# A change to a kernel

A Trainium2 kernel in raw Bass. Each change is traced through the code before it is run; then its result is given, and at the end why.

## The inputs

From the reference program:

~~~python
D_MODEL = 1024
BATCH = 1
SEQ = 256
DEPTH = 2
N_EVEN = (DEPTH + 1) // 2
N_ODD = DEPTH // 2
EPS = 1e-6
ROPE_THETA = 10000.0
D_FF = -(-(8 * D_MODEL) // (3 * 256)) * 256
CONV_WIDTH = D_MODEL // 2
POOL_WIDTH = D_MODEL - CONV_WIDTH
POOL_WINDOWS = (2, 4, 8, 16)
POOL_GROUP = POOL_WIDTH // len(POOL_WINDOWS)
SHORT_CONV_K = 3
EVEN_IN = 3 * CONV_WIDTH + POOL_WIDTH
HEAD_DIM = 64
NSA_WIDTH = D_MODEL // 2
NSA_HEADS = NSA_WIDTH // HEAD_DIM
NSA_KV_GROUPS = 2
GROUP_SIZE = NSA_HEADS // NSA_KV_GROUPS
KV_WIDTH = NSA_KV_GROUPS * HEAD_DIM
CMP_BLOCK = 32
CMP_STRIDE = 16
CMP_HIDDEN = 4 * HEAD_DIM
SEL_BLOCK = 64
N_SELECT = 8
WINDOW = 512
Q_BLOCK = 128
FORCE_SCORE = 1e4
NEG = -1e30
TINY = 1e-30
CONF_WIDTH = D_MODEL - NSA_WIDTH
CONF_K = 31
ODD_PARTS = (NSA_WIDTH, KV_WIDTH, KV_WIDTH, KV_WIDTH, KV_WIDTH, KV_WIDTH, KV_WIDTH,
             3 * NSA_HEADS, 2 * CONF_WIDTH)
ODD_IN = sum(ODD_PARTS)
DEPTH_2 = 1
W_BR = D_MODEL // 2
N_BRANCH = 3
MOBA_BLOCK = 256
def setup_inputs(seed=0):
    out = dict(first_inputs(seed))
    for name, value in second_inputs(seed + 1).items():
        if name != "x":
            out[name + "_2"] = value
    return out
def setup_inputs(seed=0):
    import zlib
    import numpy as np
    out = dict(_drawn_inputs(seed))
    spreads = {}
    factors = {'q_norm': 8.0,
     'k_norm': 8.0,
     'cmp_pos': 5.177,
     'conf_dw_b': 6.494,
     'conf_ln_g': 5.13,
     'conf_ln_b': 8.0,
     'ln_g_2': 8.0,
     'qk_g_2': 8.0,
     'sinks_2': 59.579,
     'rel_bias_2': 3.526}
    for name, (base, spread) in spreads.items():
        noise = np.random.default_rng([zlib.crc32(name.encode()), seed]).standard_normal(out[name].shape)
        drawn = base * np.exp(spread * noise) if base else spread * noise
        out[name] = jnp.asarray(drawn.astype(out[name].dtype))
    for name, factor in factors.items():
        out[name] = (out[name] * factor).astype(out[name].dtype)
    return out
~~~

## The kernel

This version passes the check below. Parts that the changes do not touch are left out, as marked.

~~~python
from contextlib import ExitStack
import numpy as np
import concourse.bass as bass
from concourse import mybir
F32 = mybir.dt.float32
F32R = mybir.dt.float32r
ALU = mybir.AluOpType
ACT = mybir.ActivationFunctionType
AX = mybir.AxisListType
P = 128
T = 256
NT = T // P
D = 1024
KC = D // P
FF = 2816
HD = 64
EPS = 1e-6
NEG = -1e30
TINY = 1e-30
CW = 512
CC = CW // P
WINDOWS = (2, 4, 8, 16)
CONF_K = 31
# ... lines 24 to 32 left out
FSTEPS = FF // FFC
# ... lines 34 to 36 left out
def constants():
    t = np.arange(T)
    inv = (1.0 / (np.float32(10000.0) ** (np.arange(0, HD, 2, dtype=np.float32) / np.float32(HD)))).astype(np.float32)
    ang = t.astype(np.float32)[:, None] * inv[None, :]
    cnt = np.stack([np.minimum(t + 1, w) for w in WINDOWS]).astype(np.float32)
    dist = 255 - np.arange(DREL)
    d0 = np.maximum(dist, 0)
    large = 16 + (np.log(np.maximum(d0, 1).astype(np.float32) / np.float32(16))
                  / np.float32(np.log(2048 / 16)) * 16).astype(np.int32)
    bucket = np.where(d0 < 16, d0, np.minimum(large, N_BUCKETS - 1))
    onehot = (bucket[None, :] == np.arange(N_BUCKETS)[:, None]).astype(np.float32)
    ok = dist >= 0
    rows = [ok] * 8 + [ok & (dist <= 128)] * 8 + [ok & (dist % 4 == 0)] * 8 + [ok & (dist % 16 == 0)] * 8 \
# ... lines 50 to 56 stand in the diff
        "c_ident": np.eye(P, dtype=np.float32),
        "c_cos": np.concatenate([np.cos(ang), np.cos(ang)], 1).astype(np.float32),
        "c_sin": np.concatenate([np.sin(ang), -np.sin(ang)], 1).astype(np.float32),
# ... lines 60 to 66 stand in the diff
def tile_list(a):
    def feature(w, c0):
        return w.rearrange("(k p) n -> p k n", p=P)[:, :, c0:c0 + 256]
    def token(w, c0, half):
        return w.rearrange("(k p) n -> p k n", p=P)[:, 4 * half:4 * half + 4, c0:c0 + 512]
# ... lines 72 to 74 left out
    mix0 = [feature(w, c) for c in (1536, 1792, 512, 1024, 0, 768, 1280, 256)]
    mix0 += [rows(a["w_out_even"][0], r) for r in (2, 3, 0, 1)]
    w = a["w_in_odd"][0]
# ... lines 78 to 87 stand in the diff
PE_TAPS = 28
DMA_RING = 1024
def build(nc, a, out):
    ctx = ExitStack()
    with ctx:
        def sb(name, shape, dt=F32):
            return ctx.enter_context(nc.sbuf_tensor(name + "_sb", shape, dt))
        def sem(name):
            return ctx.enter_context(nc.semaphore(name))
# ... lines 97 to 100 left out
        hhi = sb("hhi", [P, KC, T], F32R)
        hlo = sb("hlo", [P, KC, T], F32R)
# ... lines 103 to 110 left out
        gwhi = sb("gwhi", [P, KC, 24], F32R)
        gwlo = sb("gwlo", [P, KC, 24], F32R)
        ident = sb("ident", [P, P])
# ... lines 114 to 129 left out
        ps = ctx.enter_context(nc.psum_tensor("ps", [P, 8, 512], F32))
# ... lines 131 to 133 left out
            def carve(*shape):
                n = int(np.prod(shape))
                part = scratch[:, at[0]:at[0] + n]
                at[0] += n
                assert at[0] <= SCRATCH, at[0]
                if len(shape) > 1:
                    names = "abcd"[:len(shape)]
                    part = part.rearrange(f"p ({' '.join(names)}) -> p {' '.join(names)}",
                                          **{c: m for c, m in zip(names, shape)})
                return part
# ... lines 144 to 146 left out
        carve = carver()
# ... lines 148 to 153 left out
        carve = carver(XN)
# ... lines 155 to 163 left out
        vrow2 = carve(P)[0:CONF_K * CC, :]
# ... lines 165 to 167 left out
        relmask = carve(DREL)[0:H_TOT]
        relrow = scratch[0:H_TOT, SCRATCH - DREL:SCRATCH]
        carve = carver()
# ... lines 171 to 177 stand in the diff
        dsq = th.rearrange("p a b t -> p (a b) t")
        zp = carve(CC, T + CONF_K - 1)
        zc = carve(CC, T)
        rstd = carve(T)
        uk = carve(NT, 6, 2, HD)
# ... lines 183 to 212 left out
        carve = carver()
# ... lines 214 to 222 left out
        macc = carve(KC, T)
# ... lines 224 to 226 left out
        brT = rb
        mt = scratch[:, 0:CC * T].rearrange("p (c t) -> p c t", c=CC)
        carve = carver(SCRATCH - 8 * T)
# ... lines 230 to 242 stand in the diff
        tile_landed = [sem(f"tile_landed{r}") for r in range(RAW)]
        hi_ready, lo_ready, tile_used = sem("hi_ready"), sem("lo_ready"), sem("tile_used")
        x_landed, consts_landed = sem("x_landed"), sem("consts_landed")
# ... lines 246 to 270 left out
        s_ready, s_shifted, p_ready, pT_ready, pT_copied, pv_done, o_copied = (
            sem("s_ready"), sem("s_shifted"), sem("p_ready"), sem("pT_ready"), sem("pT_copied"),
            sem("pv_done"), sem("o_copied"))
        m1_early, m1_late, zpad_set, g_hi, g_lo, gate_tanh, gate_ready = (
            sem("m1_early"), sem("m1_late"), sem("zpad_set"), sem("g_hi"), sem("g_lo"), sem("gate_tanh"),
            sem("gate_ready"))
        th_ready, z_ready, conf_step, u_copied, u_squared, u_summed, u_mean, u_root = (
            sem("th_ready"), sem("z_ready"), sem("conf_step"), sem("u_copied"), sem("u_squared"),
# ... lines 279 to 284 stand in the diff
        kv_twice, rot_ready, roped, kc_roped, kc_heads_T, u_scaled = (
            sem("kv_twice"), sem("rot_ready"), sem("roped"), sem("kc_roped"), sem("kc_heads_T"), sem("u_scaled"))
        qk_lo, kcT_lo, kc_zero, turn_hi, turned = (
# ... lines 288 to 301 left out
        mix0, mix1 = tile_list(a)
        N_MIX0 = 0
        N_FFN0 = N_MIX0 + len(mix0)
        N_MIX1 = N_FFN0 + 3 * FSTEPS
# ... lines 306 to 308 left out
        def split_hi(act, n0, i=0):
            if isinstance(i, int) and n0 + 6 * i >= total_tiles:
                return
            act.wait_ge(tile_landed[n0 % RAW], i * (16 * 6 // RAW) + 16 * (n0 // RAW + 1))
            if not isinstance(i, int) or n0 + 6 * i >= SPLIT:
                act.wait_ge(tile_used, i * 6 + (n0 - SPLIT + 1))
            nc.scalar.activation(whi[:, n0 % SPLIT, :], raw[:, n0 % RAW, :], ACT.Copy).then_inc(hi_ready, 1)
        def split_lo(dve, n0, i=0):
            if isinstance(i, int) and n0 + 6 * i >= total_tiles:
                return
            dve.wait_ge(hi_ready, i * 6 + (n0 + 1))
            nc.vector.tensor_tensor(wlo[:, n0 % SPLIT, :], raw[:, n0 % RAW, :],
                                    whi[:, n0 % SPLIT, :].bitcast(F32), ALU.subtract).then_inc(lo_ready, 1)
        def load_tile(sp, n0, src, i=0):
            if not isinstance(i, int) or n0 + 6 * i >= RAW:
                sp.wait_ge(lo_ready, i * 6 + (n0 - RAW + 1))
            sp.dma_start(raw[:, n0 % RAW, :].rearrange("p (k n) -> p k n", k=src.shape[1]),
                         src).then_inc(tile_landed[n0 % RAW], 16)
        def product(dst, l_hi, l_lo, r_hi, r_lo, first, last):
            nc.tensor.matmul(dst, l_hi, r_hi, start=first, stop=False)
            nc.tensor.matmul(dst, l_hi, r_lo, start=False, stop=False)
            return nc.tensor.matmul(dst, l_lo, r_hi, start=False, stop=last)
        def w_parts(n, k):
            s = n % SPLIT
            return (whi[:, s, :].rearrange("p (k n) -> p k n", k=k), wlo[:, s, :].rearrange("p (k n) -> p k n", k=k))
        def wait_h(pe, e, k, bank=0):
            pe.wait_ge(h_lo, KC * e + max(k + 1, 2 * (bank - 4) + 2))
        def mm_feature(n, bank, norm=None):
            nc.tensor.wait_ge(lo_ready, n + 1)
            hi, lo = w_parts(n, KC)
            for f in range(2):
                for k in range(KC):
                    c = slice(f * P, f * P + P)
                    if f == 0 and norm is not None:
                        wait_h(nc.tensor, norm, k, bank)
# ... lines 344 to 349 stand in the diff
                for h in range(2):
                    for k in range(2):
                        tok, c = slice(i * P, i * P + P), slice(h * 512, h * 512 + 512)
                        mm = product(ps[:, bank + 2 * i + h, :], lhs_hi[:, k0 + k, tok], lhs_lo[:, k0 + k, tok],
                                     hi[:, k, c], lo[:, k, c], first and k == 0, last and k == 1)
# ... lines 355 to 357 left out
        def norm_act(act, e, v0):
# ... lines 359 to 368 left out
            nc.scalar.activation(xn[:, 1, :], x[:, 1, 0:D], ACT.Copy, scale=sinv[:, 1:2]).then_inc(xn1_ready, 1)
            for k in range(KC):
# ... lines 371 to 373 left out
                nc.scalar.activation(hhi[:, k, :], ps[:, 4 + k // 2, (k % 2) * T:(k % 2 + 1) * T], ACT.Copy,
                                     scale=vec[:, v0 + k:v0 + k + 1]).then_inc(h_hi, 1)
# ... lines 376 to 380 left out
        def norm_dve(dve, e, v0):
            dve.wait_ge(rms_inv, NT * e + 1)
            nc.vector.tensor_scalar(xn[:, 0, :], x[:, 0, 0:D], sinv[:, 0:1], None, ALU.mult).then_inc(xn_ready, 1)
            if e == 0:
# ... lines 385 to 388 left out
                nc.vector.tensor_copy(dwv[:, :, :].rearrange("p k c -> p (k c)"),
                                      ps[:, 1, 0:CONF_K * CC]).then_inc(vec_ready, 1)
# ... lines 391 to 393 left out
            for k in range(KC):
                dve.wait_ge(h_hi, KC * e + k // 2 * 2 + 2)
                nc.vector.scalar_tensor_tensor(hlo[:, k, :], ps[:, 4 + k // 2, (k % 2) * T:(k % 2 + 1) * T],
                                               vec[:, v0 + k:v0 + k + 1], hhi[:, k, :].bitcast(F32),
                                               ALU.mult, ALU.subtract).then_inc(h_lo, 1)
# ... lines 399 to 406 left out
        def add_x(dve, e, last_tile, bank=0):
# ... lines 408 to 469 left out
        def ffn_pe(pe, l, n):
# ... lines 471 to 476 left out
            def step(c, i):
# ... lines 478 to 480 left out
                for t, bank in ((g, b), (g + 1, b + 1)):
                    pe.wait_ge(lo_ready, i * 6 + (t + 1))
                    hi, lo = w_parts(t, KC)
# ... lines 484 to 529 left out
        def pair_shift(dve, jobs, p0, p):
            n = p0 + p
            for e in range(2):
                qh, ql, kh, kl, bias, v, g, col = jobs[2 * p + e]
                w, j = len(v) * P, col
                dve.wait_ge(s_ready, 2 * n + e + 1)
# ... lines 536 to 546 left out
        def pair_copy_act(act, jobs, p0, p, b0=2, step=1):
# ... lines 548 to 551 left out
            nc.scalar.activation(pT[:, n % 2, :, :].rearrange("p j q -> p (j q)")[:, 0:w],
                                 ps[:, b0 + step * (n % 2), 0:w], ACT.Copy).then_inc(pT_copied, 1)
        def pair_exp(act, jobs, p0, p):
            n = p0 + p
            for e in range(2):
                qh, ql, kh, kl, bias, v, g, col = jobs[2 * p + e]
                w, j = len(v) * P, col
                act.wait_ge(s_shifted, 2 * n + e + 1)
                row = pr[:, 2 * (n % 2) + e, 0:w]
                nc.scalar.activation(row, row, ACT.Exp, scale=-1.0, bias=nmax[:, g, j:j + 1],
                                     accum_out=psum_[:, g, j:j + 1]).then_inc(p_ready, 1)
        def pair_s1(pe, p):
            if p >= 2:
                pe.wait_ge(pT_copied, p - 1)
# ... lines 566 to 575 stand in the diff
            dve.wait_ge(s_ready, 2 * p + 2)
            nc.vector.tensor_reduce(nmax[:, g, col:col + 5:4], ps[:, b:b + 2, 0:w], AX.X,
                                    ALU.min).then_inc(s_shifted, 2)
        def pair_exp1(act, p):
# ... lines 580 to 582 left out
            for e in range(2):
                qh, ql, kh, kl, bias, v, g, col = jobs1[2 * p + e]
# ... lines 585 to 588 left out
        def group_out(act, g, dst, src=lambda bank: bank):
            act.wait_ge(pv_done, 4 * g + 4)
            nc.scalar.activation(dst, src(ps[:, O_BANK, :]), ACT.Copy).then_inc(o_copied, 1)
# ... lines 592 to 607 left out
        for i in range(NT):
            for br in range(2):
                for c in range(4):
                    for e in range(2):
                        half = slice(e * HD, e * HD + HD)
# ... lines 613 to 630 stand in the diff
            for t in range(2):
                for half in range(2):
                    n = TOK + 2 * t + half
                    pe.wait_ge(lo_ready, n + 1)
                    hi, lo = w_parts(n, 4)
                    for i in range(NT):
                        tok = slice(i * P, (i + 1) * P)
                        for k in range(4):
                            mm = product(ps[:, 4 + 2 * t + i, :], hhi[:, 4 * half + k, tok],
                                         hlo[:, 4 * half + k, tok], hi[:, k, :], lo[:, k, :],
                                         half == 0 and k == 0, half == 1 and k == 3)
                    mm.then_inc(tile_used, 1)
            n = TOK + 4
            pe.wait_ge(lo_ready, n + 1)
            pe.wait_ge(g_lo, 1)
            hi, lo = w_parts(n, KC)
            for i in range(NT):
# ... lines 648 to 651 left out
                for k in range(KC):
                    mm = product(ps[:, 2 + i, 0:256], hhi[:, k, tok], hlo[:, k, tok], hi[:, k, :],
                                 lo[:, k, :], k == 0, k == KC - 1)
            mm.then_inc(tile_used, 1)
            pe.wait_ge(kc_roped, 2)
            pe.wait_ge(kv_twice, 3)
            for i in range(NT):
                for c in range(4):
                    at = (c % 2) * T + i * P
                    mm = nc.tensor.transpose(ps[:, 6 + c // 2, at:at + P],
                                             twice[:, i, c // 2, c % 2, :, :].rearrange("p c d -> p (c d)"),
                                             ident[:, :])
# ... lines 664 to 671 stand in the diff
                    at = (c % 2) * T + i * P
                    mm = nc.tensor.transpose(ps[:, 4 + c // 2, at:at + P], hb[:, i, 4 + 2 * c:6 + 2 * c, :].rearrange("p e d -> p (e d)"),
                                             ident[:, :])
# ... lines 675 to 678 left out
            for i in range(NT):
                for br in range(2):
                    mm = nc.tensor.transpose(ps[:, 2, br * T + i * P:br * T + (i + 1) * P],
# ... lines 682 to 689 left out
            def out_rows(j, k0, first, last):
                n = OUT1 + j
                pe.wait_ge(lo_ready, n + 1)
                mm_rows(n, yhi, ylo, k0, first, last).then_inc(tile_used, 1)
# ... lines 694 to 699 left out
            def cmp_part(row, k0, k1):
                kv, half = row // 2, row % 2
                n = CMP + row
                if k0 == 0:
                    pe.wait_ge(lo_ready, n + 1)
# ... lines 705 to 708 left out
                hi, lo = w_parts(n, KC)
# ... lines 710 to 714 left out
                if k1 == KC:
                    mm.then_inc(tile_used, 1)
            def branches_T(i):
# ... lines 718 to 720 left out
                for c in range(4):
                    mm = nc.tensor.transpose(ps[:, 7, c * P:(c + 1) * P], oacc[:, i, c * P:(c + 1) * P], ident[:, :])
                mm.then_inc(oT_done, 1)
            for m in STEPS1:
                if m in CMP_PART:
                    cmp_part(*CMP_PART[m])
# ... lines 727 to 734 stand in the diff
                        pair_s1(pe, p + 1)
                    if 0 <= p < PAIRS1:
# ... lines 737 to 745 stand in the diff
                if m in HT_STEP:
                    kv = HT_STEP.index(m)
                    pe.wait_ge(hidt_copied, kv + 1)
                    if kv:
                        pe.wait_ge(kc_copied, 1)
                    for hc in range(2):
                        mm = nc.tensor.transpose(ps[:, 7, hc * 32:hc * 32 + 2 * N_CMP], hidt[:, hc * P:(hc + 1) * P],
                                                 ident[0:2 * N_CMP, 0:2 * N_CMP])
# ... lines 754 to 760 stand in the diff
                    for g in range(2):
                        for hc in range(2):
                            mm = nc.tensor.matmul(ps[0:N_CMP, 7, 128 * (kv + 1) + g * HD:128 * (kv + 1) + (g + 1) * HD],
# ... lines 764 to 766 left out
                if m == KCT_STEP:
                    pe.wait_ge(kc_step, 5)
                    pe.wait_ge(hid_copied, 2)
                    nc.tensor.transpose(ps[:, 7, KC_AT:KC_AT + N_CMP], kcn[:, 3, :, :].rearrange("p g d -> p (g d)"),
                                        ident[0:N_CMP, 0:N_CMP]).then_inc(kc_T, 1)
                if m in SC_STEP:
# ... lines 773 to 777 left out
                    for c in range(4):
                        for e in range(2):
                            half = slice(e * HD, e * HD + HD)
# ... lines 781 to 803 left out
            pe.wait_ge(conf_step, 3 * CONF_K)
            pe.wait_ge(conv3_step, CONF_K - PE_TAPS + 1)
# ... lines 806 to 820 left out
        def m1_loads(sp, late):
# ... lines 822 to 826 left out
            early_loads = (
                (gwr[:, :, :], w_gate),
                (gains[:, 0, :], a["q_norm"][0].partition_broadcast(P)),
                (gains[:, 1:3, :], k_norm[0:2].partition_broadcast(P)),
                (rot[:, 0, 0, :, :], a["c_cos"].rearrange("(i p) c -> p i c", p=P)),
# ... lines 832 to 838 stand in the diff
                (cw2[:, 1, :, :], a["cmp_w2"][0, 1].rearrange("(c p) n -> p c n", p=P)))
            for dst, src in late_loads if late else early_loads:
                sp.dma_start(dst, src).then_inc(m1_late if late else m1_early, 16)
        def mix1_act(act):
            act.wait_ge(m1_early, 16 * 5)
            nc.scalar.activation(gwhi[:, :, :], gwr[:, :, :], ACT.Copy).then_inc(g_hi, 1)
            def conf_tanh(pair):
                act.wait_ge(tile_used, CONF[pair][0] + 1)
                nc.scalar.activation(th[:, pair, :, :].rearrange("p f t -> p (f t)"), ps[:, 0, :], ACT.Tanh,
                                     scale=0.5).then_inc(th_ready, 1)
            for t in range(9):
# ... lines 850 to 852 left out
                if t == 3:
                    act.wait_ge(tile_used, TOK + 2)
# ... lines 855 to 857 left out
                if t == 5:
                    act.wait_ge(tile_used, TOK + 4)
                    for i in range(NT):
                        nc.scalar.activation(uk[:, i, 0:4, :, :].rearrange("p a g d -> p (a g d)"),
                                             ps[:, 6 + i, :], ACT.Copy).then_inc(u_copied, 1)
                if t == 6:
                    act.wait_ge(tile_used, TOK + 5)
                    for i in range(NT):
                        nc.scalar.activation(uk[:, i, 4:6, :, :].rearrange("p a g d -> p (a g d)"),
                                             ps[:, 2 + i, 0:256], ACT.Copy).then_inc(u_copied, 1)
                    for i in range(NT):
                        act.wait_ge(u_copied, 3 + i)
                        nc.scalar.activation(ksq[:, i, :, :].rearrange("p (b g) d -> p b g d", b=2),
                                             uk[:, i, 2::2, :, :], ACT.Square).then_inc(u_squared, 1)
                        nc.scalar.activation(gth[:, i, :], ps[:, 2 + i, 256:280], ACT.Tanh,
                                             scale=0.5).then_inc(gate_tanh, 1)
                if t == 7:
                    act.wait_ge(kc_heads_T, 1)
                    for b in range(2):
                        for c in range(2):
                            nc.scalar.activation(tok2[0:HD, b, c, :], ps[0:HD, 6 + b, c * T:(c + 1) * T],
                                                 ACT.Copy).then_inc(tok_ready, 1)
                            nc.scalar.activation(tok2[HD:P, b, c, 0:T - 1], ps[HD:P, 6 + b, c * T + 1:(c + 1) * T],
                                                 ACT.Copy).then_inc(tok_ready, 1)
                    conf_tanh(1)
            def flat_copy(kv):
                act.wait_ge(flat_ready, kv + 1)
                nc.scalar.activation(flat_part(yhi, kv), flat[:, kv, :, :], ACT.Copy).then_inc(flat_hi, 1)
# ... lines 886 to 888 left out
            for b in range(2):
                nc.scalar.activation(qkh[:, 0, 0, 2 * b:2 * b + 2, :].rearrange("p c t -> p (c t)"), ps[:, 4 + b, :],
                                     ACT.Copy, scale=-HD ** -0.5).then_inc(qT_ready, 1)
# ... lines 892 to 911 stand in the diff
                    nc.scalar.activation(hidt, ps[0:2 * N_CMP, 6, 0:T], ACT.Copy).then_inc(hidt_copied, 1)
                if m in GELU_STEP:
                    kv = GELU_STEP.index(m)
                    act.wait_ge(hid_T, kv + 1)
                    nc.scalar.activation(hid[:, 0, :, :],
                                         ps[:, 7, 0:64].rearrange("p (c n) -> p c n", c=2)[:, :, 0:2 * N_CMP],
                                         ACT.Copy).then_inc(hid_copied, 1)
                if m in TANH_STEP:
                    kv = TANH_STEP.index(m)
                    act.wait_ge(gelu_step, 5 * kv + 3)
                    nc.scalar.activation(hid[:, 3, :, :], hid[:, 3, :, :], ACT.Tanh,
                                         scale=0.7978845608028654).then_inc(gelu_tanh, 1)
                if m == W2_STEP[0] + 1:
                    act.wait_ge(w2_done, 1)
                    nc.scalar.activation(kcn[:, 0, :, :], ps[0:N_CMP, 7, 128:256].rearrange("p (g d) -> p g d", g=2),
                                         ACT.Copy).then_inc(kc_copied, 1)
                if m == W2_STEP[1] + 1:
                    act.wait_ge(w2_done, 2)
                    nc.scalar.activation(vcs[:, :, :], ps[0:N_CMP, 7, 256:384].rearrange("p (g d) -> p g d", g=2),
                                         ACT.Copy).then_inc(kc_copied, 1)
                if m == KCT_STEP:
                    act.wait_ge(kc_T, 1)
                    act.wait_ge(kc_zero, 2)
                    nc.scalar.activation(kcTh[:, 0:N_CMP], ps[:, 7, KC_AT:KC_AT + N_CMP],
                                         ACT.Copy).then_inc(kcT_ready, 1)
# ... lines 937 to 940 left out
                if m in PCT_STEP:
                    i = PCT_STEP.index(m)
                    act.wait_ge(pc_T, i + 1)
                    for b in range(2):
                        nc.scalar.activation(pcT[:, 4 * b:4 * b + 4, :].rearrange("p h q -> p (h q)"),
                                             ps[0:N_CMP, 6 + b, :], ACT.Copy).then_inc(pcT_ready, 1)
# ... lines 947 to 960 left out
            for b in range(2):
# ... lines 962 to 965 left out
                nc.scalar.activation(yhi[:, 4 + 2 * b:6 + 2 * b, :], dsq[:, 2 * b:2 * b + 2, :],
                                     ACT.Copy).then_inc(z_hi, 1)
# ... lines 968 to 970 left out
        def branches_hi(act, i):
            act.wait_ge(oT_done, i + 1)
            nc.scalar.activation(yhi[:, 0:4, i * P:(i + 1) * P], ps[:, 7, :].rearrange("p (c q) -> p c q", c=4),
                                 ACT.Copy).then_inc(oT_hi, 1)
        def mix1_dve(dve):
            dve.wait_ge(g_hi, 1)
            nc.vector.tensor_tensor(gwlo[:, :, :], gwr[:, :, :], gwhi[:, :, :].bitcast(F32),
                                    ALU.subtract).then_inc(g_lo, 1)
            dve.wait_ge(zpad_set, 1)
            dve.wait_ge(half_set, 1)
            def conf_z(pair):
                dve.wait_ge(th_ready, pair + 1)
# ... lines 983 to 989 stand in the diff
                for _ in range(count):
                    s = conv_at[0]
                    if s >= last:
                        return
                    conv_at[0] += 1
                    k, c = (s // 2, s % 2) if s < 2 * CONF_K else (s - 2 * CONF_K, 2)
                    src, w = zp[:, c, k:k + T], dwv[:, k, c:c + 1]
                    if k == 0:
                        dve.wait_ge(z_ready, c + 1)
                        nc.vector.tensor_scalar(zc[:, c, :], src, w, vec[:, V_DWB + c:V_DWB + c + 1], ALU.mult,
                                                ALU.add).then_inc(conf_step, 1)
                    else:
                        dve.wait_ge(conf_step, s if c == 2 else s - 1)
                        nc.vector.scalar_tensor_tensor(zc[:, c, :], src, w, zc[:, c, :], ALU.mult,
                                                       ALU.add).then_inc(conf_step, 1)
            def conv3_rest():
                for n, k in enumerate(range(PE_TAPS, CONF_K)):
                    src, w = zp[:, 3, k:k + T], dwv[:, k, 3:4]
                    if n == 0:
                        nc.vector.tensor_scalar(zc[:, 3, :], src, w, vec[:, V_DWB + 3:V_DWB + 4], ALU.mult,
                                                ALU.add).then_inc(conv3_step, 1)
                    else:
                        dve.wait_ge(conv3_step, n)
                        nc.vector.scalar_tensor_tensor(zc[:, 3, :], src, w, zc[:, 3, :], ALU.mult,
                                                       ALU.add).then_inc(conv3_step, 1)
                dve.wait_ge(conv3_step, CONF_K - PE_TAPS)
                dve.wait_ge(conv3_done, 1)
                nc.vector.tensor_tensor(zc[:, 3, :], zc[:, 3, :], ps[:, 5, 0:T], ALU.add).then_inc(conv3_step, 1)
# ... lines 1018 to 1059 left out
            def flat_low(kv):
                dve.wait_ge(flat_hi, kv + 1)
                nc.vector.tensor_tensor(flat_part(ylo, kv), flat[:, kv, :, :], flat_part(yhi, kv).bitcast(F32),
                                        ALU.subtract).then_inc(flat_lo, 1)
            def flat_blocks(kv):
# ... lines 1065 to 1069 left out
                nc.vector.tensor_tensor(flat[:, kv, :, :].rearrange("p j (g n) -> p j g n", g=2), view, pos,
                                        ALU.add).then_inc(flat_ready, 1)
            for t in range(9):
# ... lines 1073 to 1080 left out
                if t == 4:
                    dve.wait_ge(rot_ready, 3)
                    dve.wait_ge(tile_used, TOK + 2)
# ... lines 1084 to 1092 left out
                if t == 7:
                    flat_blocks(0)
                    flat_blocks(1)
                    for i in range(NT):
                        scale_u(1, i)
# ... lines 1098 to 1112 stand in the diff
                dve.wait_ge(fin_w, 4 * i + 1)
                dve.wait_ge(gate_ready, 1)
                g3 = gate3[:, i, :].rearrange("p (h b) -> p b h", b=3)
# ... lines 1116 to 1120 left out
            def weighted(dst, bank, i, b, done):
                nc.vector.tensor_tensor(dst.rearrange("p (h d) -> p h d", h=8),
                                        ps[:, bank, :].rearrange("p (h d) -> p h d", h=8),
# ... lines 1124 to 1127 left out
                weighted(oacc[:, i, :], 6, i, 0, fin_v)
            def branches_lo(i):
                dve.wait_ge(oT_hi, i + 1)
# ... lines 1131 to 1142 stand in the diff
                if m == KCT_STEP:
                    dve.wait_ge(kcT_ready, 1)
                    nc.vector.tensor_tensor(kcTl[:, 0:N_CMP], ps[:, 7, KC_AT:KC_AT + N_CMP],
                                            kcTh[:, 0:N_CMP].bitcast(F32), ALU.subtract).then_inc(kcT_lo, 1)
                if m - 1 in SC_STEP:
                    i = SC_STEP.index(m - 1)
                    s, c = pc[:, i, :, :], cst[:, i]
                    dve.wait_ge(cs_ready, i + 1)
                    nc.vector.tensor_tensor(s.rearrange("p (b q) n -> p b q n", b=2),
                                            bc(bc(unseen[:, i, :], 4, 1), 2, 1),
                                            ps[:, 6:8, 0:64].rearrange("p b (q n) -> p b q n", q=4)[:, :, :, 0:N_CMP],
                                            ALU.subtract).then_inc(cs_step, 1)
# ... lines 1155 to 1157 left out
                    nc.vector.tensor_tensor(s, s, bc(c[:, 0, :], N_CMP, 2), ALU.subtract).then_inc(cs_step, 1)
                if m - 2 in SC_STEP:
# ... lines 1160 to 1164 left out
                    nc.vector.tensor_reduce(c[:, 1, :], s, AX.X, ALU.add).then_inc(cs_step, 1)
# ... lines 1166 to 1169 left out
                if m in FIN_STEP:
                    finish(FIN_STEP.index(m))
                if m in OC_SUM_STEP:
                    compressed(OC_SUM_STEP.index(m))
                if m == SUM_STEP:
                    dve.wait_ge(fin_v, 1)
                    dve.wait_ge(fin_p, 3)
                    nc.vector.tensor_tensor(oacc[:, 0, :], oacc[:, 0, :], ot[:, 0, :], ALU.add).then_inc(oacc_ready, 1)
                if m == OT_STEP + 1:
                    branches_lo(0)
# ... lines 1180 to 1186 stand in the diff
            dve.wait_ge(pv_done, PAIRS1)
            weighted(ot[:, 1, :], O_BANK, 1, 2, o_copied)
            dve.wait_ge(o_copied, 4)
            dve.wait_ge(fin_v, 3)
            nc.vector.tensor_tensor(oacc[:, 1, :], oacc[:, 1, :], ot[:, 1, :], ALU.add).then_inc(oacc_ready, 1)
            dve.wait_ge(ln_mm, 1)
            nc.vector.tensor_tensor(zc[:, :, :], zc[:, :, :], bc(ps[:, 5, T:2 * T], CC, 1), ALU.subtract)\
                .then_inc(ln_dev, 1)
            branches_lo(1)
            split_lo(dve, OUT1 + 2)
# ... lines 1197 to 1200 left out
            for b in range(2):
                dve.wait_ge(z_hi, b + 1)
                nc.vector.tensor_tensor(ylo[:, 4 + 2 * b:6 + 2 * b, :], dsq[:, 2 * b:2 * b + 2, :],
                                        yhi[:, 4 + 2 * b:6 + 2 * b, :].bitcast(F32), ALU.subtract).then_inc(z_lo, 1)
# ... lines 1205 to 1207 left out
        def mix1_pool(pool):
            pool.wait_ge(x_added, 8)
            nc.gpsimd.memset(zp[:, :, 0:CONF_K - 1], 0.0).then_inc(zpad_set, 1)
# ... lines 1211 to 1227 left out
            for i in range(NT):
                pool.wait_ge(u_copied, i + 1)
                nc.gpsimd.tensor_copy(twice[:, i, 1, :, :, :], bc(uk[:, i, 1, :, :], 2, 2)).then_inc(kv_twice, 1)
# ... lines 1231 to 1235 left out
            nc.gpsimd.tensor_scalar(gate3[:, :, :], gth[:, :, :], 0.5, 0.5, ALU.mult, ALU.add).then_inc(gate_ready, 1)
            def gelu(kv):
# ... lines 1238 to 1241 left out
                nc.gpsimd.tensor_scalar(hid[:, 2], hid[:, 1], 0.044715, 1.0, ALU.mult, ALU.add).then_inc(gelu_step, 1)
                pool.wait_ge(gelu_step, 5 * kv + 2)
                nc.gpsimd.tensor_tensor(hid[:, 3], hid[:, 2], h, ALU.mult).then_inc(gelu_step, 1)
                pool.wait_ge(gelu_tanh, kv + 1)
                nc.gpsimd.tensor_scalar(hid[:, 4], hid[:, 3], 1.0, 0.5, ALU.add, ALU.mult).then_inc(gelu_step, 1)
                pool.wait_ge(gelu_step, 5 * kv + 4)
# ... lines 1248 to 1254 stand in the diff
            pool.wait_ge(kc_summed, 1)
            nc.gpsimd.tensor_scalar(kc_ss[:, 1, :], kc_ss[:, 0, :], 1.0 / HD, EPS, ALU.mult, ALU.add)\
                .then_inc(kc_step, 1)
# ... lines 1258 to 1271 left out
            nc.gpsimd.tensor_tensor(ot[:, 0, :], ot[:, 0, :], ot[:, 1, :], ALU.add).then_inc(fin_p, 1)
# ... lines 1273 to 1282 left out
        G_ROW = ((0, 1), (2, 3), (2, 3), (2, 3), (4, 5))
# ... lines 1284 to 1286 left out
        for u in range(5):
            jobs = []
            for hh in range(2):
                for i in range(NT):
                    for h in range(4 * hh, 4 * hh + 4):
                        half = slice((h % 2) * HD, (h % 2) * HD + HD)
# ... lines 1293 to 1395 left out
        def bank(use):
# ... lines 1397 to 1411 left out
        def blk2_pe(pe):
            pe.wait_ge(x_added, 16)
            norm_pe(pe, 4)
            for e in order:
                if e[0] == "weights":
# ... lines 1417 to 1419 left out
                    if kind in "qkvs" or kind == "kv":
# ... lines 1421 to 1423 left out
                        hi, lo = w_parts(n, kc)
# ... lines 1425 to 1431 left out
                    elif kind == "G":
                        if part == 0:
                            wait_use(pe, use0)
                        hi, lo = w_parts(n, KC)
# ... lines 1436 to 1439 left out
                    else:
# ... lines 1441 to 1443 left out
                        hi, lo = w_parts(n, 4)
# ... lines 1445 to 1494 left out
        T_COUNT, at = {}, 0
# ... lines 1496 to 1530 left out
        def turn_gain(item):
            row = G_ROW[item[1]]
            return qk8[:, row[0]:row[0] + 1] if item[0] == "q" else vec[:, V_QK + row[1]:V_QK + row[1] + 1]
        def blk2_act(act):
            act.wait_ge(h_lo, 5 * KC)
            act.dma_start(nsink[:, 0, :], a["sinks_2"][0].partition_broadcast(P)).then_inc(sink_landed, 16)
            for e in order:
                if e[0] == "weights" and e[4] == 0:
                    split_hi(act, e[2] + 2)
                elif e[0] == "empty":
# ... lines 1541 to 1564 left out
                    elif kind == "s":
                        for i in range(NT):
                            nc.scalar.activation(gth2[:, i, :], ps[:, bank(use0 + i), :], ACT.Tanh,
                                                 scale=0.5).then_inc(b_tanh, 1)
# ... lines 1569 to 1623 left out
                elif e[0] == "merged":
# ... lines 1625 to 1628 left out
                    for k in range(2):
                        nc.scalar.activation(merged(yhi, hhi, r, k), macc[:, 2 * r + k, :], ACT.Copy,
                                             scale=0.5).then_inc(m_hi, 1)
# ... lines 1632 to 1647 left out
        def blk2_dve(dve):
            dve.wait_ge(sink_landed, 16)
            nc.vector.tensor_scalar(nsink[:, 1, :], nsink[:, 0, :], -1.0, None, ALU.mult).then_inc(c_step, 1)
            for e in order:
# ... lines 1652 to 1685 left out
                elif e[0] == "turn":
                    _, item, use = e
                    for b in range(1 if item[0] == "kv" else 2):
                        hi, lo = turn_part(qkh, item, b), turn_part(qkl, item, b)
# ... lines 1690 to 1869 left out
        def _(act):
# ... lines 1871 to 1891 left out
            for j in range(CC):
                nc.scalar.activation(yhi[:, CC + j, :], ps[:, j // 2, (j % 2) * T:(j % 2 + 1) * T], ACT.Copy,
                                     scale=vec[:, V_POOL_S + j:V_POOL_S + j + 1]).then_inc(y_hi, 1)
# ... lines 1895 to 2066 left out
~~~

## The check

Each version is built for the chip and then run in the instruction-level simulator with its race detector on. The run must end, and the outputs must be finite and agree with the reference within bounds. A version can fail by a data race, a semaphore race, a deadlock, NaN or inf, wrong values, a read of memory that it has not written, or a refusal by the build. The simulator fills memory that was never written with NaN and refuses most reads of bytes that still belong to an earlier tile.

## Change 1, to the kernel above

~~~diff
--- before.py
+++ after.py
@@ -50,7 +50,9 @@
         + [ok & (dist < 128)] * 8
     relmask = np.where(np.stack(rows), 0.0, NEG).astype(np.float32)
     p = np.arange(P)
-    causal = np.where(p[:, None] + P - t[None, :] >= 0, 0.0, NEG).astype(np.float32)
+    past = np.arange(P + HD)[None, :] - HD - p[:, None] % HD
+    unit = (past == 0).astype(np.float32)
+    hide = np.where(past > 0, -NEG, 0.0).astype(np.float32)
     cmp_end = np.arange(N_CMP) * 16 + 31
     seen = (cmp_end[None, :] <= t[:, None]).astype(np.float32)
     return {
@@ -60,7 +62,8 @@
         "c_rcnt": (np.float32(1) / cnt).astype(np.float32),
         "c_onehot": onehot,
         "c_relmask": relmask,
-        "c_causal": causal,
+        "c_unit": unit,
+        "c_hide": hide,
         "c_seen": seen,
         "c_unseen": np.where(seen > 0, 0.0, NEG).astype(np.float32),
     }
@@ -78,10 +81,11 @@
     conf = 512 + 6 * 128 + 24
     mix1 = [feature(w, conf + 512), feature(w, conf)]
     mix1 += [token(w, 0, 0), token(w, 0, 1), token(w, 512, 0), token(w, 512, 1), feature(w, 1024)]
-    mix1 += [feature(w, conf + 768), feature(w, conf + 256)]
+    mix1 += [feature(w, conf + 768)]
     for kv in range(2):
         c = a["cmp_w1"][0, kv].rearrange("(k p) n -> p k n", p=P)
         mix1 += [c[:, 0:8, :], c[:, 8:16, :]]
+    mix1 += [feature(w, conf + 256)]
     mix1 += [rows(a["w_out_odd"][0], r) for r in range(4)]
     return mix0, mix1
 SCRATCH = 18600
@@ -171,7 +175,7 @@
         usq = carve(NT, 8, HD)
         ot = usq.rearrange("p i h d -> p i (h d)")
         ksq = carve(NT, 4, HD)
-        causal = carve(T)
+        unit, hide = carve(P + HD), carve(P + HD)
         assert carve.at[0] <= XN
         carve = carver(XN)
         th = carve(2, 2, T)
@@ -230,13 +234,13 @@
         assert max(last) <= SCRATCH - 8 * T, last
         pr = carve(4, T)
         pT = carve(2, 4, P)
+        unit_r, hide_r = (t[:, :, :].rearrange("p k n -> p (k n)") for t in (gwhi, gwlo))
         def diagonals(qk, y):
             places = [qk[:, 0, 1, :, :], qk[:, 1, 1, :, :], y[:, 4:8, :], qk[:, 1, 0, 2:4, :]]
             flat_places = [p.rearrange("p c t -> p (c t)") for p in places]
             return [p[:, k * P:(k + 1) * P] for p in flat_places for k in range(p.shape[1] // P)][:PE_TAPS]
         dgh, dgl = diagonals(qkh, yhi), diagonals(qkl, ylo)
         zh = hhi[:, 0:2, :].rearrange("p c t -> p (c t)")[:, 0:T + CONF_K - 1]
-        ident_r, mask_r = hhi[:, 2, 0:P], hhi[:, 2, P:T]
         zl = hlo[:, 0:2, :].rearrange("p c t -> p (c t)")[:, 0:T + CONF_K - 1]
         bias_dram = nc.dram_tensor("bias_rows_dram", (H_TOT, SKEW_ROWS, DREL), F32, kind="Internal").ap()
         JOB_START, JOB_TAIL = (2, 1, 1, 1, 0), (1, 1, 1, 14, 1)
@@ -279,6 +283,7 @@
             sem("u_summed"), sem("u_mean"), sem("u_root"))
         rope_v, heads_T, qT_ready, tok_ready = sem("rope_v"), sem("heads_T"), sem("qT_ready"), sem("tok_ready")
         hidt_copied, hid_T = sem("hidt_copied"), sem("hid_T")
+        hide_set = sem("hide_set")
         dw_hi, dw_lo, diag_ready, z3_hi, z3_lo, conv3_done, conv3_step = (
             sem("dw_hi"), sem("dw_lo"), sem("diag_ready"), sem("z3_hi"), sem("z3_lo"), sem("conv3_done"),
             sem("conv3_step"))
@@ -344,6 +349,15 @@
                     mm = product(ps[:, bank, f * T:(f + 1) * T], hi[:, k, c], lo[:, k, c],
                                  hhi[:, k, :], hlo[:, k, :], k == 0, k == KC - 1)
             mm.then_inc(tile_used, 1)
+        def feature_half(n, bank, f):
+            nc.tensor.wait_ge(lo_ready, n + 1)
+            hi, lo = w_parts(n, KC)
+            for k in range(KC):
+                c = slice(f * P, f * P + P)
+                mm = product(ps[:, bank, f * T:(f + 1) * T], hi[:, k, c], lo[:, k, c], hhi[:, k, :], hlo[:, k, :],
+                             k == 0, k == KC - 1)
+            if f == 1:
+                mm.then_inc(tile_used, 1)
         def mm_rows(n, lhs_hi, lhs_lo, k0, first, last, bank=0):
             hi, lo = w_parts(n, 2)
             for i in range(NT):
@@ -566,10 +580,14 @@
             two, b = jobs1[2 * p:2 * p + 2], 2 * (p % 2)
             w = len(two[0][5]) * P
             for e, (qh, ql, kh, kl, bias, v, g, col) in enumerate(two):
+                half = slice(e * HD, e * HD + HD)
                 nc.tensor.matmul(ps[:, b + e, 0:w], qh, kh, start=True, stop=False)
-                nc.tensor.matmul(ps[:, b + e, w - P:w], ident_r, mask_r, start=False, stop=False)
                 nc.tensor.matmul(ps[:, b + e, 0:w], qh, kl, start=False, stop=False)
-                nc.tensor.matmul(ps[:, b + e, 0:w], ql, kh, start=False, stop=True).then_inc(s_ready, 1)
+                nc.tensor.matmul(ps[:, b + e, 0:w], ql, kh, start=False, stop=False)
+                for at in (HD, 0):
+                    mm = nc.tensor.matmul(ps[:, b + e, w - P:w], unit_r[half, at:at + P], hide_r[half, at:at + P], start=False,
+                                          stop=(at == 0))
+                mm.then_inc(s_ready, 1)
         def pair_max1(dve, p):
             g, col, b = jobs1[2 * p][6], jobs1[2 * p][7], 2 * (p % 2)
             w = len(jobs1[2 * p][5]) * P
@@ -613,18 +631,21 @@
                         q, keys = slice(i * P, (i + 1) * P), slice(0, (i + 1) * P)
                         jobs1.append((qkh[half, 0, 0, c, q], qkl[half, 0, 0, c, q],
                                       qkh[half, 1, 0, br, keys], qkl[half, 1, 0, br, keys],
-                                      causal[:, (1 - i) * P:T], [uk[:, j, 3 + 2 * br, e, :] for j in range(i + 1)],
+                                      None, [uk[:, j, 3 + 2 * br, e, :] for j in range(i + 1)],
                                       2 * i + br, c + 4 * e))
-        TOK, CMP, OUT1 = N_MIX1 + 2, N_MIX1 + 9, N_MIX1 + 13
-        CONF = ((N_MIX1, N_MIX1 + 1), (N_MIX1 + 7, N_MIX1 + 8))
+        TOK, CMP, OUT1 = N_MIX1 + 2, N_MIX1 + 8, N_MIX1 + 13
+        CONF = ((N_MIX1, N_MIX1 + 1), (N_MIX1 + 7, N_MIX1 + 12))
         PAIRS1 = len(jobs1) // 2
-        CMP_PART = {-2: (0, 0, KC), 0: (1, 0, KC), 6: (2, 0, KC), 8: (3, 0, KC)}
-        SPLIT_STEP = {-2: CMP + 2, 2: CMP + 3, 7: OUT1, 13: OUT1 + 1}
-        HID_STEP, HT_STEP, GELU_STEP, TANH_STEP, W2_STEP = (3, 13), (4, 14), (5, 15), (7, 17), (9, 19)
-        KCT_STEP, SC_STEP, PCT_STEP, OC_STEP = 16, (17, 25), (21, 29), (23, 31)
-        FIN_STEP, OC_SUM_STEP, SUM_STEP, OT_STEP = (20, 31), (24, 32), 26, 31
+        CMP_PART = {-2: (0, 0, KC), 0: (1, 0, 4), 2: (1, 4, KC), 4: (2, 0, 4), 6: (2, 4, KC), 8: (3, 0, 4),
+                    10: (3, 4, KC)}
+        CONF_STEP, Z_STEP, ZH_STEP, ZL_STEP = (12, 13), 14, 15, 16
+        HI_STEP, LO_STEP = {1: CMP + 3, 5: CMP + 4, 9: OUT1, 13: OUT1 + 1}, {3: CMP + 3, 7: CMP + 4, 11: OUT1,
+                                                                           15: OUT1 + 1}
+        HID_STEP, HT_STEP, GELU_STEP, TANH_STEP, W2_STEP = (3, 11), (4, 12), (5, 13), (7, 15), (9, 17)
+        KCT_STEP, SC_STEP, PCT_STEP, OC_STEP = 14, (15, 23), (19, 27), (21, 29)
+        FIN_STEP, OC_SUM_STEP, SUM_STEP, OT_STEP = (18, 30), (22, 31), 26, 31
         GROUP_STEP, CONV3_REST = (8, 16, 24), 30
-        STEPS1, CONV3_STEP = range(-2, 33), range(1, 28, 2)
+        STEPS1, CONV3_STEP = range(-2, 33), range(17, 31)
         def mix1_pe(pe):
             mm_feature(CONF[0][0], 0, 2)
             mm_feature(CONF[0][1], 1)
@@ -664,8 +685,6 @@
             mm.then_inc(kc_heads_T, 1)
             pe.wait_ge(th_ready, 1)
             mm_feature(CONF[1][0], 0)
-            pe.wait_ge(z_ready, 2)
-            mm_feature(CONF[1][1], 1)
             pe.wait_ge(u_scaled, 2)
             for i in range(NT):
                 for c in range(4):
@@ -727,8 +746,8 @@
                 if m == -2:
                     pe.wait_ge(qk_lo, 3)
                     pe.wait_ge(th_ready, 2)
-                    pe.wait_ge(z_ready, 4)
-                    pe.wait_ge(z3_hi, 2)
+                    pe.wait_ge(z_ready, 2)
+                    pe.wait_ge(hide_set, 2)
                 if m % 2 == 0:
                     p = m // 2
                     if p + 1 < PAIRS1:
@@ -737,9 +756,13 @@
                         pair_t(pe, jobs1, 0, p, 0, 2)
                     if p >= 1:
                         pair_pv(pe, jobs1, 0, p - 1)
+                if m in CONF_STEP:
+                    f = CONF_STEP.index(m)
+                    feature_half(CONF[1][1], 5, f)
                 if m in CONV3_STEP:
                     k = 2 * CONV3_STEP.index(m)
                     if k == 0:
+                        pe.wait_ge(z_ready, 4)
                         pe.wait_ge(z3_lo, 1)
                         pe.wait_ge(diag_ready, 2 * PE_TAPS)
                     conv3((k, k + 1))
@@ -754,7 +777,7 @@
                     mm.then_inc(hid_T, 1)
                 if m in W2_STEP:
                     kv = W2_STEP.index(m)
-                    pe.wait_ge(m1_late, 16 * 6)
+                    pe.wait_ge(m1_late, 16 * 7)
                     pe.wait_ge(gelu_step, 5 * (kv + 1))
                     if kv:
                         pe.wait_ge(cs_step, 1)
@@ -832,7 +855,8 @@
                 (rot[:, 0, 1, :, :], a["c_sin"].rearrange("(i p) c -> p i c", p=P)))
             late_loads = (
                 (g2[:, :], k_norm[2].partition_broadcast(N_CMP)),
-                (causal[:, :], a["c_causal"]),
+                (unit[:, :], a["c_unit"]),
+                (hide[:, :], a["c_hide"]),
                 (seen[:, :, :], a["c_seen"].rearrange("(i p) c -> p i c", p=P)),
                 (unseen[:, :, :], a["c_unseen"].rearrange("(i p) c -> p i c", p=P)),
                 (cw2[:, 0, :, :], a["cmp_w2"][0, 0].rearrange("(c p) n -> p c n", p=P)),
@@ -892,20 +916,22 @@
             act.wait_ge(heads_T, 2)
             nc.scalar.activation(qkh[:, 1, 0, 0:2, :].rearrange("p c t -> p (c t)"), ps[:, 2, :],
                                  ACT.Copy).then_inc(qT_ready, 1)
-            act.wait_ge(z_ready, 4)
-            act.wait_ge(m1_late, 16 * 6)
-            nc.scalar.activation(zh, zp[:, 3, :], ACT.Copy).then_inc(z3_hi, 1)
-            nc.scalar.activation(ident_r, ident[:, :], ACT.Copy)
-            nc.scalar.activation(mask_r, causal[:, P:T], ACT.Copy, scale=-1.0).then_inc(z3_hi, 1)
+            act.wait_ge(m1_late, 16 * 7)
+            nc.scalar.activation(unit_r, unit[:, :], ACT.Copy).then_inc(hide_set, 1)
+            nc.scalar.activation(hide_r, hide[:, :], ACT.Copy).then_inc(hide_set, 1)
             for m in STEPS1:
-                if m in SPLIT_STEP:
-                    split_hi(act, SPLIT_STEP[m])
+                if m in HI_STEP:
+                    split_hi(act, HI_STEP[m])
                 if m % 2 == 0:
                     p = m // 2
                     if p + 1 < PAIRS1:
                         pair_exp1(act, p + 1)
                     if 0 <= p < PAIRS1:
                         pair_copy_act(act, jobs1, 0, p, 0, 2)
+                if m == ZH_STEP:
+                    act.wait_ge(z_ready, 4)
+                    act.wait_ge(tile_used, CONF[1][1] + 1)
+                    nc.scalar.activation(zh, zp[:, 3, :], ACT.Copy).then_inc(z3_hi, 1)
                 if m in HID_STEP:
                     kv = HID_STEP.index(m)
                     act.wait_ge(tile_used, CMP + 2 * kv + 2)
@@ -983,7 +1009,7 @@
                 dve.wait_ge(tile_used, CONF[pair][1] + 1)
                 for f in range(2):
                     nc.vector.scalar_tensor_tensor(zp[:, 2 * pair + f, CONF_K - 1:], th[:, pair, f, :], 1.0,
-                                                   ps[:, 1, f * T:(f + 1) * T], ALU.add, ALU.mult)\
+                                                   ps[:, (1, 5)[pair], f * T:(f + 1) * T], ALU.add, ALU.mult)\
                         .then_inc(z_ready, 1)
             conv_at = [0]
             def conf_taps(count, last=2 * CONF_K):
@@ -1098,15 +1124,12 @@
                     flat_low(0)
                     flat_low(1)
                 conf_taps((0, 3, 6, 5, 0, 1, 4, 2, 3)[t])
-            conf_z(1)
             for b in range(3):
                 dve.wait_ge(qT_ready, b + 1)
                 part = (slice(None), 0, 0, slice(2 * b, 2 * b + 2)) if b < 2 else (slice(None), 1, 0, slice(0, 2))
                 hi, lo = (t[part].rearrange("p c t -> p (c t)") for t in (qkh, qkl))
                 nc.vector.scalar_tensor_tensor(lo, ps[:, (4, 5, 2)[b], :], -HD ** -0.5 if b < 2 else 1.0,
                                                hi.bitcast(F32), ALU.mult, ALU.subtract).then_inc(qk_lo, 1)
-            dve.wait_ge(z3_hi, 1)
-            nc.vector.tensor_tensor(zl, zp[:, 3, :], zh.bitcast(F32), ALU.subtract).then_inc(z3_lo, 1)
             def finish(i):
                 dve.wait_ge(p_ready, 16 * i + 16)
                 nc.vector.reciprocal(rsum[:, 2 * i:2 * i + 2, :], psum_[:, 2 * i:2 * i + 2, :]).then_inc(fin_w, 1)
@@ -1131,12 +1154,17 @@
                 nc.vector.tensor_tensor(ylo[:, 0:4, i * P:(i + 1) * P], ps[:, 7, :].rearrange("p (c q) -> p c q", c=4),
                                         yhi[:, 0:4, i * P:(i + 1) * P].bitcast(F32), ALU.subtract).then_inc(oT_lo, 1)
             dve.wait_ge(bias_written, 16)
-            dve.wait_ge(m1_late, 16 * 6)
+            dve.wait_ge(m1_late, 16 * 7)
             for m in STEPS1:
-                if m in SPLIT_STEP:
-                    split_lo(dve, SPLIT_STEP[m])
+                if m in LO_STEP:
+                    split_lo(dve, LO_STEP[m])
                 if m % 2 == 0 and m // 2 + 1 < PAIRS1:
                     pair_max1(dve, m // 2 + 1)
+                if m == Z_STEP:
+                    conf_z(1)
+                if m == ZL_STEP:
+                    dve.wait_ge(z3_hi, 1)
+                    nc.vector.tensor_tensor(zl, zp[:, 3, :], zh.bitcast(F32), ALU.subtract).then_inc(z3_lo, 1)
                 if m == W2_STEP[0] + 2:
                     dve.wait_ge(kc_step, 1)
                     nc.vector.tensor_reduce(kc_ss[:, 0, :], kcn[:, 1, :, :], AX.X, ALU.add).then_inc(kc_summed, 1)
@@ -1180,7 +1208,8 @@
                 if m == CONV3_REST:
                     conf_taps(3 * CONF_K, 3 * CONF_K)
                     conv3_rest()
-                conf_taps(2, 3 * CONF_K)
+                if m not in LO_STEP:
+                    conf_taps(2 if m % 2 == 0 else 3, (2 if m < Z_STEP else 3) * CONF_K)
             dve.wait_ge(fin_v, 2)
             dve.wait_ge(fin_p, 4)
             nc.vector.tensor_tensor(oacc[:, 1, :], oacc[:, 1, :], ot[:, 0, :], ALU.add).then_inc(fin_v, 1)
@@ -1248,7 +1277,7 @@
                 nc.gpsimd.tensor_tensor(hid2[:, kv], hid[:, 4], h, ALU.mult).then_inc(gelu_step, 1)
             gelu(0)
             pool.wait_ge(kc_copied, 1)
-            pool.wait_ge(m1_late, 16 * 6)
+            pool.wait_ge(m1_late, 16 * 7)
             raw_kc = kcn[:, 0, :, :]
             nc.gpsimd.tensor_tensor(kcn[:, 1, :, :], raw_kc, raw_kc, ALU.mult).then_inc(kc_step, 1)
             nc.gpsimd.tensor_tensor(kcn[:, 2, :, :], raw_kc, bc(g2[:, :], 2, 1), ALU.mult).then_inc(kc_step, 1)
~~~

### Trace

1. Hunks in order.
   - `constants`: `causal` is replaced by `unit` and `hide`, each [128, 192].
   - `tile_list`: the `conf + 256` tile moves behind the four `cmp_w1` tiles.
   - Scratch: `causal` (256 floats) becomes `unit, hide` (384 floats).
   - `unit_r`, `hide_r` are views of `gwhi`, `gwlo`. The old `ident_r`, `mask_r` in `hhi[:, 2]` are gone.
   - New semaphore `hide_set` and new `feature_half`.
   - `pair_s1`: one K=128 mask matmul becomes two K=64 ones.
   - `CMP`, `CONF` and the step tables are renumbered.
   - PE: the second conf tile goes to bank 5 at steps 12 and 13; conv3 runs in steps 17 to 30.
   - `m1_late` waits go from 6 to 7 DMAs.
   - ACT: `unit_r`/`hide_r` copies, `HI_STEP`, and `zh` at step 15.
   - DVE: `conf_z(1)` at step 14, `zl` at step 16, `LO_STEP`, and new tap counts.

2. Does the mask hide the right keys? `unit[p, j]` is 1 at j = 64 + p%64, and `hide` is 1e30 at j > 64 + p%64. Take row r of either half. At `at = 64`, the stationary column m is 1 for m = r, and moving column n is 1e30 for n > r, giving queries 0 to 63. At `at = 0`, m = 64 + r and n > 64 + r, giving queries 64 to 127. Row 0 masks keys 1 to 127, row 63 keys 64 to 127, query 64 keys 65 to 127, and query 127 none. The sign is positive because q was scaled by `-HD ** -0.5`, with `ALU.min` and an exp at scale -1. The masking is exact and causal.

3. Matmul legality. `gwhi` holds 8*24 = 192 elements, exactly P + HD, and both views are F32R. `half` starts at partition 0 or 64, as `qh` does. All five matmuls of one e use one row tile and one bank `b + e`, so different row tiles never share a bank; that matters because the Trainium skill's PSUM page says such writes must be synchronized. `start=True` appears once over 0:w, and the `at == 0` matmul carries stop and then `s_ready`. Pairs still add two to `s_ready`. The `None` left in the job tuple is unread by the printed `pair_s1` and `pair_max1`.

4. Can ACT overwrite `gwhi`/`gwlo` too early? The gate product reads them in the TOK+4 section, and its `tile_used` increment comes after. ACT has waited `tile_used, TOK + 5` at t == 6 before the new copies. DVE's write of `gwlo` and its read of `gwhi` precede `g_lo`, which PE waited for. The writes are ordered. PE reads the new data only after `pe.wait_ge(hide_set, 2)` at m = -2, before `pair_s1(pe, 0)`.

5. Late loads. The old list is g2, causal, seen, unseen and two cw2, six in all; the new one has seven. Four printed waits become 16*7, the total count, so no intermediate value is trusted. Space: usq 1024, ksq 512, plus 384 gives 1920 floats against the old 1792. `XN` is not printed. It bounds a layout shared with `xn`, whose two 1024-float rows suggest 2048, but that is not shown. The issuing waits of the late DMAs are left out.

6. Tile numbering, N = N_MIX1. The list is 0 and 1 conf, 2 to 6 token, 7 `conf+768`, 8 to 11 cmp, 12 `conf+256`, 13 to 16 out. This gives `CMP = N+8`, `CONF[1] = (N+7, N+12)`, `OUT1 = N+13`. PE consumes N+7, then N+8 (step -2), N+9 (0 and 2), N+10 (4 and 6), N+11 (8 and 10), N+12 (12 and 13). That is monotone, so `tile_used` keeps its meaning.

7. Splits. The old first in-loop split was old CMP+2 = N+11; the new first is CMP+3 = N+11, so the pre-loop splits still end at N+10. SPLIT is not printed; try 3.
   - ACT step 1 needs `tile_used` N+9, given by PE step -2.
   - Step 5 needs N+10, given by step 2.
   - Step 9 needs N+11, given by step 6.
   - Step 13 needs N+12, given by step 10.
   - Each DVE low split follows two steps later. PE needs N+11 at step 8 (low at 3) and N+12 at step 12 (low at 7).

   Each producer sits at an earlier step, so no cycle forms.

8. Could `feature_half` collide in bank 5? The last earlier reader is DVE's `qk_lo` at b = 1, and PE waits `qk_lo, 3` at m = -2. The f = 1 start clears bits over the bank, but f = 0 is already complete and its data stays. DVE's `conf_z(1)` waits `tile_used` N+13, set only by f == 1, and reads `(1, 5)[pair]`. Conv3 overwrites bank 5 at step 17 after `pe.wait_ge(z_ready, 4)`. Both directions are closed.

9. Bank 1 loses the `z_ready, 2` wait before `mm_feature`, along with that product. Its next writer is pair 0 at m = -2, which now waits `z_ready, 2`; bank 0 waits `th_ready, 2`.

10. Can `zh` overwrite `hhi` while conf still reads it? ACT waits `tile_used, CONF[1][1] + 1`, the final `hhi`/`hlo` product, and also `z_ready, 4`. DVE writes `zl` over `hlo` after `z3_hi`, which follows that ACT wait. PE waits `z3_lo, 1` at step 17. The chain is PE 13, DVE 14, ACT 15, DVE 16, PE 17, with no back edge.

11. Tap counts. Before the loop 24 taps are issued. Steps -2 to 13 give eight even steps (16) and odd steps -1, 1, 5, 9, 13 (15), so 55, below 62. Step 14 adds 2 and 15 is skipped; steps 16 to 29 add 35, so 92. Step 30 calls up to 93. Channel 2 begins after `z_ready` 3. `CONV3_STEP` has 14 entries and k runs 0 to 26, covering all 28 taps. DVE's `conv3_done` wait at step 30 needs PE step 30, whose pair work needs ACT step 28.

12. Compressed branch. HID 11 needs `tile_used` N+12 from PE 10. HT 12 needs `kc_copied` from ACT 10; GELU is 13, KCT 14, SC 15. DVE's `cs_step` at 16 precedes W2 at 17; PCT 19 and OC 21 follow. The second SC at 23 follows `compressed(0)` at 22. FIN at 18 needs `p_ready` 16, given at step 12; FIN at 30 needs 32, given at step 28. Row 2 now starts at step 4, before that step's printed `hidt_copied` wait by HT. Bank 6 then depends on a wait inside lines 705 to 708, which are left out. The start flag for split rows is likewise unprinted. `th` now lives until step 14, and any aliasing in lines 183 to 212 is unprinted too.

13. Weighing. No printed line yields a fault. The riskiest new access is the bank 5 and `hhi` reuse, closed by `act.wait_ge(tile_used, CONF[1][1] + 1)` and `pe.wait_ge(z_ready, 4)`. What remains is the row 2 overwrite of bank 6 (a race if unguarded), the `th` lifetime and `XN`, all on unseen lines. The forecast is a pass.

Verdict before the run: it passes the check (chance of passing: 77 in 100).

### Result

The version passed the check. It also gave the right result on a Trainium2 chip.

## Why change 1 passed

A near version produced NaN or inf:

~~~text
NonfiniteError: dt.float32@scratch_sb_set+4220:[[18600, 128], [1, 1024]]_acted has 112640 nonfinite elements, 85.9375%
~~~

From that version to this one (the hunks that bear on the fault; 4 others are left out):

~~~diff
--- before.py
+++ after.py
@@ -235,4 +235,5 @@
         pr = carve(4, T)
         pT = carve(2, 4, P)
+        unit_r, hide_r = (t[:, :, :].rearrange("p k n -> p (k n)") for t in (gwhi, gwlo))
         def diagonals(qk, y):
             places = [qk[:, 0, 1, :, :], qk[:, 1, 1, :, :], y[:, 4:8, :], qk[:, 1, 0, 2:4, :]]
@@ -241,5 +242,4 @@
         dgh, dgl = diagonals(qkh, yhi), diagonals(qkl, ylo)
         zh = hhi[:, 0:2, :].rearrange("p c t -> p (c t)")[:, 0:T + CONF_K - 1]
-        unit_r, hide_r = (hhi[:, c, :].rearrange("p (j q) -> p j q", j=2) for c in (2, 3))
         zl = hlo[:, 0:2, :].rearrange("p c t -> p (c t)")[:, 0:T + CONF_K - 1]
         bias_dram = nc.dram_tensor("bias_rows_dram", (H_TOT, SKEW_ROWS, DREL), F32, kind="Internal").ap()
@@ -918,6 +918,6 @@
                                  ACT.Copy).then_inc(qT_ready, 1)
             act.wait_ge(m1_late, 16 * 7)
-            nc.scalar.activation(unit_r, unit[:, :, :], ACT.Copy).then_inc(hide_set, 1)
-            nc.scalar.activation(hide_r, hide[:, :, :], ACT.Copy).then_inc(hide_set, 1)
+            nc.scalar.activation(unit_r, unit[:, :], ACT.Copy).then_inc(hide_set, 1)
+            nc.scalar.activation(hide_r, hide[:, :], ACT.Copy).then_inc(hide_set, 1)
             for m in STEPS1:
                 if m in HI_STEP:
~~~

The change moves the last conf tile into the pair loop. `feature_half(CONF[1][1], 5, f)` therefore reads all eight chunks of `hhi` and `hlo` at steps 12 and 13, while the mask operands must be ready before step -2. The two cannot share storage. This version puts the masks in dead storage: `unit_r, hide_r = (... for t in (gwhi, gwlo))`. The last gate product ends before `act.wait_ge(tile_used, TOK + 5)`, and the copies follow that wait.

The near version used `hhi[:, c, :]` for c in (2, 3). Its copies were ordered before the loop, so no race arose. However, `feature_half` multiplied weights by 0/1 selectors in chunk 2 and by 1e30 entries in chunk 3. The message reports nonfinite data in a 1024-element scratch region, likely `zc`, since `carve(CC, T)` has that size and is built from this product. The exact overflowing instruction is not shown; squaring values near that size is the likely place. The rule comes from the code: a buffer may be reused only after its last reader.

The old kernel also kept its masks in `hhi[:, 2]`, but there `mm_feature(CONF[1][1], 1)` ran first, and the copies waited for `z_ready, 4`. The remaining overwrite, `zh`, now waits for `tile_used, CONF[1][1] + 1`.

The trace in hindsight. The forecast was right. Step 4 decided it: it finds the last readers of `gwhi` and `gwlo` before the copies. Step 10 does the same for `zh` over `hhi`. The trace did not spell out why the masks had to leave `hhi`.

Steps 5, 7, 12 and 13 rested partly on unprinted lines: `XN`, a trial SPLIT of 3, the guard of bank 6, and the life of `th`. The pass removes these as causes of a failure in this run, though it does not show the hidden lines or confirm SPLIT. The near version also bears on `XN`: its two masks took 512 floats, 1024 + 512 + 512 = 2048 in all, and it was built, so 1920 fits.

To carry over. When a product is moved later, list every buffer it reads and check each overwrite of those buffers, including small constants parked there, against its new last read. Semaphores that order the overwrite first give wrong data without a race.
